# A change to a kernel

A Trainium2 kernel in raw Bass. Each change is traced through the code before it is run; then its result is given, and at the end why.

## The inputs

From the reference program:

~~~python
D_MODEL = 1024
BATCH = 1
SEQ = 512
DEPTH = 1
DEC_BATCH = 1
DEC_SEQ = 64
PAST_LEN = 512
CHUNK = 64
EPS = 1e-6
MIX_W = D_MODEL
SSD_W = MIX_W // 2
S5_W = MIX_W - SSD_W
SSD_HEAD_DIM = 64
SSD_HEADS = SSD_W // SSD_HEAD_DIM
SSD_GROUPS = 2
SSD_STATE = 128
CONV_K = 4
CONV_CH = SSD_W + 2 * SSD_GROUPS * SSD_STATE
S5_GROUP_CH = 16
S5_GROUPS = S5_W // S5_GROUP_CH
S5_STATE = 64
N_PROJ = SSD_W + CONV_CH + SSD_HEADS + S5_W
MEM_LEN = 256
X_HEADS = 4
X_HEAD_DIM = D_MODEL // X_HEADS
N_EXPERT_GROUPS = 4
EXPERTS_PER_GROUP = 8
N_EXPERTS = N_EXPERT_GROUPS * EXPERTS_PER_GROUP
TOP_K_INNER = 2
EXPERT_FF = 256
kernel_name = "hymba_ssd_s5_memxattn_hmoe_stream_step"
~~~

The reference program's inputs, by name, type and shape:

~~~text
x_prompt: float32 [1, 512, 1024]
x_sample: float32 [1, 64, 1024]
cache_conv: float32 [1, 1, 3, 1024]
state_ssd: float32 [1, 1, 8, 64, 128]
state_s5_re: float32 [1, 1, 32, 64]
state_s5_im: float32 [1, 1, 32, 64]
cache_mem_k: float32 [1, 1, 256, 4, 256]
cache_mem_v: float32 [1, 1, 256, 4, 256]
mem_prompt: float32 [1, 256, 1024]
norm_mix: float32 [1, 1024]
w_in: float32 [1, 1024, 2056]
conv_w: float32 [1, 4, 1024]
conv_b: float32 [1, 1024]
dt_bias: float32 [1, 8]
a_log: float32 [1, 8]
d_skip: float32 [1, 8]
ssd_norm: float32 [1, 512]
s5_a_re: float32 [1, 32, 64]
s5_a_im: float32 [1, 32, 64]
s5_log_dt: float32 [1, 32]
s5_b_re: float32 [1, 32, 64, 16]
s5_b_im: float32 [1, 32, 64, 16]
s5_c_re: float32 [1, 32, 16, 64]
s5_c_im: float32 [1, 32, 16, 64]
s5_d: float32 [1, 32, 16]
s5_w_glu: float32 [1, 512, 512]
w_out: float32 [1, 1024, 1024]
norm_x: float32 [1, 1024]
norm_mem: float32 [1, 1024]
w_q: float32 [1, 1024, 1024]
w_k: float32 [1, 1024, 1024]
w_v: float32 [1, 1024, 1024]
w_o: float32 [1, 1024, 1024]
norm_ffn: float32 [1, 1024]
w_router_group: float32 [1, 1024, 4]
b_router_group: float32 [1, 4]
w_router_expert: float32 [1, 1024, 4, 8]
b_router_expert: float32 [1, 4, 8]
w_gate: float32 [1, 32, 1024, 256]
w_up: float32 [1, 32, 1024, 256]
w_down: float32 [1, 32, 256, 1024]
norm_final: float32 [1024]
~~~

## The kernel

This version passes the check below. Parts that the changes do not touch are left out, as marked.

~~~python
from contextlib import ExitStack
import concourse.bass as bass
from concourse import mybir
ALU = mybir.AluOpType
ACT = mybir.ActivationFunctionType
AX = mybir.AxisListType
F32 = mybir.dt.float32
I32 = mybir.dt.int32
U32 = mybir.dt.uint32
P = 128
D = 1024
KD = D // P
NP, NS = 512, 64
T = NP + NS
TOK = [(0, 128), (128, 128), (256, 128), (384, 128), (512, 64)]
NT = len(TOK)
HALF = T // 2
EPS = 1e-6
SSD_W, S5_W = 512, 512
HEADS, HD, NST = 8, 64, 128
CONV_K, CONV_CH = 4, 1024
N_PROJ = 2056
COL_Z, COL_XBC, COL_DT, COL_U = 0, 512, 1536, 1544
GRP, GC, SN = 32, 16, 64
Q8 = 8
NJ = T // Q8
PAIRS = GRP // 2
SUP = NJ // 8
MEM, XH, XD = 256, 4, 256
NG, EG, NE, FF = 4, 8, 32, 256
CW = 256
SLOTS = 6
CONV_COLS = 3 + NP + 3 + NS
CONV_OUT = CONV_COLS - 3
SAMPLE_COL = NP + 3
XC = [0, 128, 256, 384, SAMPLE_COL]
CAP = 80
DEAL = 5 if CAP % 5 == 0 else 4
DB = 32
XS = 96
PASSES = -(-T // CAP)
SETS = 5
BODY = 4
SKIP = float(1 << 12)
FAR = -1e30
O_STEP = NT + 2
Q_FILL = {0: [(4, 0), (5, 0)], 1: [(6, 0)], 2: [(7, 0)], 3: [(4, 1)], 4: [(5, 1)], 5: [(6, 1)], 6: [(7, 1)]}
LATE = [4, 0, 1, 2, 3]
BY_PE = [1, 2, 3]
Q_FIRST = [(m, h) for m in range(4) for h in range(2)][1:]
TWO_PI = 6.283185307179586
PI_A, PI_B, PI_C = 6.28125, 0.0019350051879882812, 3.0199159819e-07
MAGIC = 12582912.0
IN = ["x_prompt", "x_sample", "cache_conv", "state_ssd", "state_s5_re", "state_s5_im",
      "cache_mem_k", "cache_mem_v", "mem_prompt", "norm_mix", "w_in", "conv_w", "conv_b", "dt_bias",
      "a_log", "d_skip", "ssd_norm", "s5_a_re", "s5_a_im", "s5_log_dt", "s5_b_re", "s5_b_im",
      "s5_c_re", "s5_c_im", "s5_d", "s5_w_glu", "w_out", "norm_x", "norm_mem", "w_q", "w_k", "w_v",
      "w_o", "norm_ffn", "w_router_group", "b_router_group", "w_router_expert", "b_router_expert",
      "w_gate", "w_up", "w_down", "norm_final"]
OUT = [("y_prompt", (1, NP, D)), ("y_sample", (1, NS, D)), ("conv_p", (1, 1, 3, CONV_CH)),
       ("ssd_p", (1, 1, HEADS, HD, NST)), ("s5_re_p", (1, 1, GRP, SN)), ("s5_im_p", (1, 1, GRP, SN)),
       ("mem_k_p", (1, 1, MEM, XH, XD)), ("mem_v_p", (1, 1, MEM, XH, XD)),
       ("conv_s", (1, 1, 3, CONV_CH)), ("ssd_s", (1, 1, HEADS, HD, NST)),
       ("s5_re_s", (1, 1, GRP, SN)), ("s5_im_s", (1, 1, GRP, SN))]
def plan_psum():
    plan = []
    def add(stage, who, *index):
        plan.append((stage, index, who))
    for t in range(2):
        for h in range(2):
            add("xT", "act", t, h)
    add("vec", "dve")
    add("s5par", "dve")
    for h in range(2):
        add("xT", "act", 2, h)
    for m in range(2):
        add("u", "act", m, 0)
    for t in (3, 4):
        for h in range(2):
            add("xT", "act", t, h)
    for m in range(2, 4):
        add("u", "act", m, 0)
# ... lines 83 to 113 left out
    def prep(c):
        add("tot", "act", c)
        add("cs", "act", c)
        for hg in range(2):
            add("seg", "act", c, hg)
        add("cb", "dve", c)
        add("xs", "dve", c)
        add("bt", "act", c)
# ... lines 122 to 162 left out
    def o_tile(t):
        if t >= 2:
            add("route", "dve", t - 2)
        if t >= 3:
            add("rank", "dve", t - 3)
        for h in range(2):
            add("o", "dve", t, h)
        if t >= 1:
            for h in range(2):
                add("fT", "act", t - 1, h)
# ... lines 173 to 193 left out
def build(nc, a, o):
    plan = plan_psum()
    job, rank, count = {}, {}, {"act": 0, "dve": 0}
    for j, (stage, index, who) in enumerate(plan):
        count[who] += 1
        job[(stage,) + index] = j
        rank[j] = (who, count[who])
    def dram(name, pattern, **k):
        return a[name].rearrange(pattern, **k)
    xf_dram = nc.dram_tensor("ffn_rows", (T, D), F32).ap()
    y2_dram = nc.dram_tensor("expert_rows", (2 * T, D), F32).ap()
    with ExitStack() as ctx:
        def sb(name, shape, dt=F32):
            return ctx.enter_context(nc.sbuf_tensor(name, shape, dt))
        def sem(name):
            return ctx.enter_context(nc.semaphore(name))
# ... lines 210 to 218 left out
        rows = sb("row_stage", [P, 3, D])
        ident = sb("ident", [P, P])
# ... lines 221 to 253 left out
        xT = act_a[:, :].rearrange("p (k t) -> p k t", k=KD)
# ... lines 255 to 257 left out
        def view(reg, off, *shape):
            n = 1
            for s in shape:
                n *= s
            v = reg[:, off:off + n]
            if len(shape) == 2:
                return v.rearrange("p (a b) -> p a b", a=shape[0])
            if len(shape) == 3:
                return v.rearrange("p (a b c) -> p a b c", a=shape[0], b=shape[1])
            if len(shape) == 4:
                return v.rearrange("p (a b c d) -> p a b c d", a=shape[0], b=shape[1], c=shape[2])
            return v
# ... lines 270 to 281 left out
        R = view(reg_r, 0, 2, PAIRS, 8, GC)
        G = view(reg_g, 0, 2, PAIRS, 9 * GC)
        WT = view(reg_t, 0, PAIRS, 2, P)
        Tm = view(reg_t, 0, GRP, P)
        U = view(reg_u, 2048, GRP, NJ)
# ... lines 287 to 289 left out
        SS = view(reg_r, 0, 2 * PAIRS, NJ + 1)
# ... lines 291 to 299 left out
        XDT = [view(r, 0, HEADS, HD) for r in ssd_buf]
        XDE = [view(r, 512, HEADS, HD) for r in ssd_buf]
        DU = [view(r, 1024, HEADS, P) for r in ssd_buf]
        MM = [view(r, 2048, HEADS, P) for r in ssd_buf]
        CB = [view(r, 3072, 2, P) for r in ssd_buf]
        BT = [view(r, 3328, 2, P) for r in ssd_buf]
        EC = [view(r, 3584, 4, P) for r in ssd_buf]
        acc = view(reg_t, 0, 4, P)
        xsd = [view(reg_t, 512, 4, P), view(reg_t, 1024, 4, P)]
        ST = [view(reg_t, 1536, HEADS * HD), view(reg_t, 2048, HEADS * HD)]
# ... lines 310 to 317 left out
        PR = [view(reg_r, 512 * i, 2, MEM) for i in range(2)]
        PT = [view(reg_r, 1024 + 512 * i, 4, P) for i in range(2)]
        H = view(reg_u, 0, NT, D)
        xg = [view(reg_r, 1024 * i, D) for i in range(2)]
        yo = [view(reg_r, 2048 + 1024 * i, D) for i in range(2)]
# ... lines 323 to 326 left out
            def __init__(self, reg, first, end):
                self.reg, self.at, self.end = reg, first, end
            def take(self, *shape):
                n = 1
                for k in shape:
                    n *= k
                v = view(self.reg, self.at, *shape)
                self.at += n
                assert self.at <= self.end
                return v
# ... lines 337 to 339 left out
        before = passing.take(NT, NE)
# ... lines 341 to 356 left out
        diag = rows[:, 0, :].rearrange("p (k t q) -> p k t q", k=2, t=4)
# ... lines 358 to 364 left out
        banks = [ctx.enter_context(nc.psum_tensor(f"bank{i}", [P, 512], F32)) for i in range(8)]
# ... lines 366 to 416 left out
        def down_block(b, blk, quarter):
            p0 = DB * 3 if quarter == 3 else DB * blk
            spot = blk if quarter == 3 else quarter
            n_ = min(CAP, DB * (blk + 1)) - DB * blk
            return banks[4 + 2 * b + spot // 2][p0:p0 + n_, CW * (spot % 2):CW * (spot % 2 + 1)]
        def norm_len(n):
            return staged[n][1] if n < NORM_H else TOK[(n - NORM_H) % NT][1]
        def regroup_u(eng, k):
            for g in range(8):
                eng.dma_start(U[GC * k:GC * (k + 1), g::8, :], uT[GC * g:GC * (g + 1), :, 7 - k, :]).then_inc(U_ready, 16)
        def bank_of(*key):
            return banks[job[key] % 8]
        def wait_filled(eng, *key):
            eng.wait_ge(filled, job[key] + 1)
            return bank_of(*key)
        def wait_emptied(eng, *key):
            who, n = rank[job[key]]
            eng.wait_ge(emptied[who], n)
# ... lines 435 to 448 left out
        CH_U, CH_Z, CH_XBC, CH_GLU, CH_KV, CH_OUT, CH_Q, CH_O = 0, 2, 4, 8, 9, 17, 21, 25
        NCH = len(chunks)
        assert NCH == CH_O + 4
        def slot(c):
            return ring[:, c % SLOTS, :, :]
        def wait_chunk(eng, c):
            eng.wait_ge(ring_loaded[c % SLOTS], 16 * (c // SLOTS + 1))
# ... lines 456 to 458 left out
        NORM_X, NORM_M, NORM_H, NORM_F, NORM_Y = 0, 5, 7, 12, 17
        ROW_SLOT = [0, 1, 2, 0, 1, 0, 1]
        ROW_TURN = [1, 1, 1, 2, 2, 3, 3]
        LAST = NE // 2 - 1
# ... lines 463 to 467 left out
        WSET = [[t1, ring_k[5], ring_k[0]], [c0, g0, c1], [g1, ring_k[1], ring_k[2]],
                [ring_k[3], ring_k[4], b0], [b1, a0, a1]]
        WRING = {(0, 1): 5, (0, 2): 0, (2, 1): 1, (2, 2): 2, (3, 0): 3, (3, 1): 4}
        WSEM = [[ring_loaded[WRING[s, part]] if (s, part) in WRING else more_loaded[3 * s + part]
                 for part in range(3)] for s in range(SETS)]
        WDENSE = {(s, part): len(range(WRING[s, part], NCH, SLOTS)) if (s, part) in WRING else 0
                  for s in range(SETS) for part in range(3)}
        PREFETCH = [(0, 1), (0, 2), (1, 1), (2, 0), (0, 0), (1, 0), (1, 2), (2, 1), (2, 2), (3, 0), (3, 1), (3, 2),
                    (4, 0), (4, 1), (4, 2)]
        def set_of(n):
            return 0 if n in (0, NE - 1) else 1 + (n - 1) % BODY
        def load_no(n):
            return (0 if n == 0 else 1) if set_of(n) == 0 else (n - 1) // BODY
        LOADS = [len([n for n in range(NE) if set_of(n) == s]) for s in range(SETS)]
        WFREE = {(s, part): chunk_end[max(c for c in range(NCH) if c % SLOTS == k)] for (s, part), k in WRING.items()}
# ... lines 483 to 488 left out
        def wait_expert_chunk(eng, part, n, i, p):
            s = set_of(n)
            eng.wait_ge(WSEM[s][part], 16 * LOADS[s] * p + 16 * i + 16 * (WDENSE[s, part] + load_no(n) + 1))
        def overflow_passes(eng, run_pass):
            eng.wait_ge(flag_ready, 1)
            over = eng.value_load(flag[0:1, 0:1], min_val=0, max_val=1)
            with eng.If(over > 0):
                with eng.Fori(1, PASSES) as p:
                    run_pass(p)
# ... lines 498 to 500 left out
        def _(sp):
            def load_rows(n):
                sp.dma_start(rows[0:staged[n][1], ROW_SLOT[n], :], staged[n][0]).then_inc(row_loaded[ROW_SLOT[n]], 16)
            def load_chunk(c):
                if c >= SLOTS:
                    wait_filled(sp, *chunk_end[c - SLOTS])
                dst = slot(c).rearrange("p (k c) n -> p k (c n)", c=2) if c == CH_GLU else slot(c)
                sp.dma_start(dst, chunks[c]).then_inc(ring_loaded[c % SLOTS], 16)
            def load_gain(g, name):
                src = a[name] if name == "norm_final" else a[name].rearrange("o d -> (o d)")
                sp.dma_start(gain[:, g, :], src.partition_broadcast(P)).then_inc(gain_loaded[g], 16)
# ... lines 512 to 522 left out
            for n in (3, 4):
                wait_filled(sp, "xT", n - 3, 1)
                load_rows(n)
            for ri, name in enumerate(("s5_c_re", "s5_c_im")):
# ... lines 527 to 576 left out
            def load_h(t):
                sp.dma_start(H[0:TOK[t][1], t, :], x_rows[t]).then_inc(h_loaded, 16)
# ... lines 579 to 587 left out
            def load_part(e, s, part):
                sp.dma_start(WSET[s][part], experts_of[part][bass.ds(e, 1), :, :]
                             .rearrange("e p n -> p (e n)")).then_inc(WSEM[s][part], 16)
            def reload(p, i, n, used_by):
                N = NE * p + BODY * i + used_by
                for part in range(3):
                    if part < 2:
                        sp.wait_ge(gu_done, N + 1)
                    else:
                        sp.wait_ge(dn_done, 2 * N + 2)
                    load_part(BODY * i + n, set_of(n), part)
# ... lines 599 to 617 left out
            def rows_scattered(p):
                first = p * (LAST + 1)
                for b in range(2):
                    sp.wait_ge(scattered[b], 16 * (first + LAST + 1))
                    sp.sem_inc(rows_seen, 1)
# ... lines 623 to 626 left out
            def sp_again(p):
                sp_pass(p)
                rows_scattered(p)
# ... lines 630 to 644 left out
        def _(pool):
            n = [0]
            def step(ins):
                n[0] += 1
                return ins.then_inc(pstep, 1)
            def sync():
                pool.wait_ge(pstep, n[0])
# ... lines 652 to 674 left out
            def over_c(v):
                return v[:, :, :].rearrange("p k q -> p q k").unsqueeze(3).to_broadcast([P, PAIRS, 9, GC])
            def over_k(v):
                return v.unsqueeze(2).to_broadcast([P, PAIRS, 9, GC])
# ... lines 679 to 722 left out
            for b in range(2):
                pool.memset(xg[b][0:XS], 0.0).then_inc(xg_zero, 1)
            pool.wait_ge(xg_zero, 2)
            for i in range(3):
                pool.wait_ge(f_stored[i], 16 * len(range(i, NT, 3)))
            def gather(n, i, p, reused=True):
                b, N = n % 2, NE * p + 2 * i + n
                if reused:
# ... lines 731 to 734 left out
                    pool.wait_ge(gx_copied, (NE - 2) * p + 2 * i + (n - 1))
                    pool.sem_inc(waits_done, 1)
                    rows_now = cur_x[0:CAP, b:b + 1]
                else:
                    rows_now = idx_x[0:CAP, n:n + 1]
                pool.indirect_dma_start(
                    out=xg[b][0:CAP], out_offset=None, in_=xf_dram[:, :],
                    in_offset=bass.IndirectOffsetOnAxis(ap=rows_now, axis=0),
                    bounds_check=T - 1, oob_is_err=False).then_inc(gathered[b], 16)
            def scatter(n, i, p, reused=True):
                b, N = n % 2, NE * p + 2 * i + n
                if reused:
                    pool.wait_ge(scattered[b], 16 * (NE // 2) * p + 16 * i + 16 * (n // 2))
                    pool.sem_inc(waits_done, 1)
                pool.tensor_copy(cur_y[0:CAP, b:b + 1], idx_y[0:CAP, bass.ds(2 * i + n, 1)]).then_inc(gy_copied, 1)
                pool.wait_ge(gy_copied, N + 1)
                pool.wait_ge(yo_act, N + 2)
                pool.wait_ge(yo_dve, N + 2)
                pool.sem_inc(waits_done, 1)
                pool.indirect_dma_start(
                    out=y2_dram[:, :], out_offset=bass.IndirectOffsetOnAxis(ap=cur_y[0:CAP, b:b + 1], axis=0),
                    in_=yo[b][0:CAP], in_offset=None,
                    bounds_check=2 * T - 1, oob_is_err=False).then_inc(scattered[b], 16)
            def pool_pass(p):
                again = not isinstance(p, int)
                pool.wait_ge(idx_ready, p + 1)
                pool.sem_inc(waits_done, 1)
                for n in range(3):
                    gather(n, 0, p, reused=n >= 2)
                for n in range(3):
                    gather(n + 3, 0, p)
                    scatter(n, 0, p, reused=again or n >= 2)
                with pool.Fori(0, (NE - 6) // 2) as i:
                    for n in range(3, 5):
                        gather(n + 3, i, p)
                        scatter(n, i, p)
                for n in range(NE - 3, NE):
                    scatter(n, 0, p)
                for b in range(2):
                    pool.wait_ge(scattered[b], 16 * (NE // 2) * p + 16 * (NE // 2))
                pool.sem_inc(pass_done, 1)
            pool_pass(0)
            overflow_passes(pool, pool_pass)
        @block.tensor
        def _(pe):
            def claim(*key):
                j = job[key]
                if j >= 8:
                    who, m = rank[j - 8]
                    pe.wait_ge(emptied[who], m)
                return banks[j % 8]
            def turn(out, in_):
                m = in_.shape[0]
                return pe.transpose(out, in_, ident[0:m, 0:m])
            def turn_rows(stage, t, first, L):
                for h in range(2):
                    ps = claim(stage, t, h)
                    if h == 0:
                        pe.wait_ge(normed, first + t + 1)
                    for k in range(4):
                        kk = 4 * h + k
                        s = ROW_SLOT[first + t] if first < NORM_H else t % 3
                        m = turn(ps[:, P * k:P * k + L], rows[0:L, s, P * kk:P * (kk + 1)])
                    m.then_inc(filled, 1)
            pe.wait_ge(ident_ready, 1)
            turn_rows("xT", 0, NORM_X, P)
            turn_rows("xT", 1, NORM_X, P)
            pe.wait_ge(consts, 1)
            pe.wait_ge(vec_loaded, 16 * VEC_LOADS)
            ps = claim("vec")
            for k in range(8):
                m = turn(ps[:, 9 * k:9 * k + 9], vec_rows[0:9, P * k:P * (k + 1)])
            m.then_inc(filled, 1)
            pe.wait_ge(par_loaded, 16 * PAR_LOADS)
            ps = claim("s5par")
            for k in range(5):
                turn(ps[:, 16 * k:16 * k + 16], p_rows[0:16, k, :])
            m = turn(ps[0:2 * GC, 80:96], s5d_rows[0:16, :])
            m.then_inc(filled, 1)
            turn_rows("xT", 2, NORM_X, P)
            def project_half(stage, c, mt, h, x):
                ps = claim(stage, mt, h)
                for k in range(KD):
                    m = pe.matmul(ps[:, 0:HALF], slot(c)[:, k, P * (mt % 2):P * (mt % 2 + 1)],
                                  x[:, k, HALF * h:HALF * (h + 1)], start=(k == 0), stop=(k == KD - 1))
                m.then_inc(filled, 1)
            def project(stage, first_chunk, m0, m1, x):
                for mt in range(m0, m1):
                    c = first_chunk + mt // 2
                    wait_chunk(pe, c)
                    for h in range(2):
                        project_half(stage, c, mt, h, x)
            def project_u(h, m0, m1):
                wait_emptied(pe, "xT", 2 + 2 * h, 1)
                for mt in range(m0, m1):
                    wait_chunk(pe, CH_U + mt // 2)
                    project_half("u", CH_U + mt // 2, mt, h, xT)
            project_u(0, 0, 2)
            turn_rows("xT", 3, NORM_X, P)
            turn_rows("xT", 4, NORM_X, NS)
            project_u(0, 2, 4)
            for ri in range(2):
# ... lines 837 to 841 left out
            project_u(1, 0, 4)
            project("z", CH_Z, 0, 4, xT)
            for b in range(8):
                ps = claim("wT", b)
# ... lines 846 to 877 left out
            def dt_part(t, k):
                (t0, L), p0, c0 = TOK[t], 32 * (t % 4), P * (t // 4)
                return pe.matmul(ps[p0:p0 + HEADS, c0:c0 + L], w_dt[:, k, :], xT[:, k, t0:t0 + L],
                                 start=(k == 0), stop=(k == KD - 1))
# ... lines 882 to 913 left out
            def y_turned(i):
                for h in range(2):
                    ps = claim("yT", i, h)
                    wait_emptied(pe, "y", i, 1)
                    for s in range(4):
                        m = turn(ps[:, NJ * s:NJ * (s + 1)], Yj[0:NJ, i % 2, 4 * h + s, :])
                    m.then_inc(filled, 1)
# ... lines 921 to 951 left out
            def prep(c):
# ... lines 953 to 957 left out
                pe.matmul(ps[0:L, 0:8], tri_gt[0:L, 0:L], da_v[0:L, c, :], start=True, stop=True)
                pe.matmul(ps[:, 8:16], ones[0:L, :], da_v[0:L, c, :], start=True, stop=True).then_inc(filled, 1)
                ps = claim("cs", c)
                for h in range(HEADS):
# ... lines 962 to 965 left out
                for hg in range(2):
                    ps = claim("seg", c, hg)
                    pe.wait_ge(du_ready, c + 1)
                    pe.matmul(ps[0:L, 0:4 * L], tri_gt[0:L, 0:L], DU[b][0:L, 4 * hg:4 * hg + 4, 0:L],
                              start=True, stop=True).then_inc(filled, 1)
                ps = claim("cb", c)
                if c == 0:
# ... lines 973 to 984 left out
                m.then_inc(filled, 1)
            def memory(stage, first_chunk, c):
                wait_chunk(pe, first_chunk + c)
                wait_emptied(pe, "memT", 1, 1)
                for t in range(2):
                    ps = claim(stage, c, t)
                    for k in range(KD):
                        m = pe.matmul(ps[:, 0:CW], mnT[:, k, P * t:P * (t + 1)], slot(first_chunk + c)[:, k, :],
                                      start=(k == 0), stop=(k == KD - 1))
                    m.then_inc(filled, 1)
# ... lines 995 to 1045 left out
            for t, (t0, L) in enumerate(TOK):
# ... lines 1047 to 1050 left out
                if t >= 3:
                    m.then_inc(filled, 1)
            def turn_k(stage, k_rows):
                for b in range(4):
                    ps = claim(stage, b)
                    for i in range(2):
                        for t in range(2):
                            kk = 2 * b + i
                            off = MEM * i + P * t
                            m = turn(ps[:, off:off + P], k_rows[:, t, P * kk:P * (kk + 1)])
                    m.then_inc(filled, 1)
            memory("k_mem", CH_KV + 4, 3)
            wait_emptied(pe, "k_mem", 3, 1)
            turn_k("kT", k_tok)
            def token_tile(stage, first_chunk, x, t, between=None):
                t0, L = TOK[t]
                if L == NS:
# ... lines 1068 to 1128 left out
            def turn_probs(n):
                L, b = TOK[n % NT][1], n % 2
                ps = claim("pT", n)
                pe.wait_ge(pn_ready, n + 1)
                heads = 1 if L == NS else 2
                for h in range(heads):
                    for k in range(2):
                        i = 2 * h + k
                        m = turn(ps[:, P * i:P * (i + 1)], PR[b][:, h, P * k:P * (k + 1)])
                m.then_inc(filled, 1)
# ... lines 1139 to 1144 left out
                    for dt_ in range(2):
                        i = 2 * h + dt_
                        d0 = P * (2 * (2 * hp + h) + dt_)
                        for k in range(2):
                            probs = PT[b][:, k, NS * h:NS * (h + 1)] if L == NS else PT[b][:, 2 * h + k, :]
                            m = pe.matmul(ps[:, P * i:P * i + L], v_tok[seq][:, k, d0:d0 + P], probs,
                                          start=(k == 0), stop=(k == 1))
                m.then_inc(filled, 1)
            def route_tile(t):
                t0, L = TOK[t]
                ps = claim("route", t)
                wait_emptied(pe, "fT", t, 1)
                for k in range(KD):
                    for half in range(L // HD):
                        m = pe.matmul(ps[HD * half:HD * (half + 1), 0:NG + NE],
                                      xT[:, k, t0 + HD * half:t0 + HD * (half + 1)], w_rt[:, k, :],
                                      start=(k == 0), stop=(k == KD - 1))
                m.then_inc(filled, 1)
            def rank_tile(t):
                L = TOK[t][1]
                ps = claim("rank", t)
                pe.wait_ge(ind_ready, t + 1)
                if t >= 1:
                    pe.matmul(ps[0:L, 0:NE], ones[:, 0:L], before[:, t, :], start=True, stop=False)
                for k in range(2):
                    m = pe.matmul(ps[0:L, 0:NE], tri_lt[0:L, 0:L], ind[k][0:L, t, :],
                                  start=(t == 0 and k == 0), stop=(k == 1))
                m.then_inc(filled, 1)
            def route_earlier(t):
                if t == 2:
                    pe.wait_ge(route_loaded, 64)
                if t >= 2:
                    route_tile(t - 2)
                if t >= 3:
                    rank_tile(t - 3)
            def o_tile(t):
                wait_emptied(pe, "pv", NT + t)
                if t < NT - 1:
                    route_earlier(t)
                token_tile("o", CH_O, mix, t, between=lambda: route_earlier(t))
                if t >= 1:
                    turn_rows("fT", t - 1, NORM_F, TOK[t - 1][1])
            for n in range(2 * NT + 1):
                if n >= 1:
# ... lines 1189 to 1192 left out
                for m, h in Q_FILL.get(n, ()):
                    wait_chunk(pe, CH_Q + m // 2)
                    project_half("q", CH_Q + m // 2, m, h, xT)
                if n >= O_STEP:
                    o_tile(n - O_STEP)
            o_tile(NT - 1)
            route_tile(NT - 2)
            turn_rows("fT", NT - 1, NORM_F, TOK[NT - 1][1])
            route_tile(NT - 1)
            for t in range(NT - 3, NT):
                rank_tile(t)
            def slot_table(ps, t):
                L = TOK[t][1]
                for k in range(2):
                    m = pe.matmul(ps[0:CAP, 0:2 * NE], oh[k][0:L, t, :], mv[k][0:L, t].rearrange("p v e -> p (v e)"),
                                  start=(t == 0 and k == 0), stop=(t == NT - 1 and k == 1))
                return m
            ps = claim("slots")
# ... lines 1211 to 1214 left out
            ps = claim("total")
            pe.matmul(ps[:, 0:NE], ones[:, :], before[:, NT - 1, :], start=True, stop=False)
            for k in range(2):
                m = pe.matmul(ps[:, 0:NE], ones[0:NS, :], ind[k][0:NS, NT - 1, :], start=False, stop=(k == 1))
# ... lines 1219 to 1221 left out
            def turn_x(pp, b):
                pe.wait_ge(gathered[b], 16 * pp + 16)
                for k in range(4):
                    m = turn(banks[b][:, CAP * k:CAP * (k + 1)], xg[b][0:CAP, 4 + k::KD])
                m.then_inc(turned_x, 1)
            def gate_up(N, n, i, p, reused=True):
                s, b = set_of(n), n % 2
                gate, up = [w.rearrange("p (k n) -> p k n", k=KD) for w in WSET[s][0:2]]
                pe.wait_ge(xT_act, N + 1)
                pe.wait_ge(xT_dve, N + 1)
                if reused:
                    pe.wait_ge(hid_ready, N)
                for part, (w, done) in enumerate(((gate, gate_done), (up, gu_done))):
                    wait_expert_chunk(pe, part, n, i, p)
                    for j in range(2):
                        for k in range(KD):
                            for half in range(2):
                                cols = slice(HD * half, HD * (half + 1))
                                m = pe.matmul(banks[2 + part][cols, CAP * j:CAP * (j + 1)], w[:, k, j::2][:, cols],
                                              xgT[b][:, k, 0:CAP], start=(k == 0), stop=(k == KD - 1))
                    m.then_inc(done, 1)
            def down_rows(N, n, i, p, reused=True):
                s, b = set_of(n), n % 2
                down = WSET[s][2]
                pe.wait_ge(hid_ready, N + 1)
                wait_expert_chunk(pe, 2, n, i, p)
                if reused:
                    pe.wait_ge(yo_act, N)
                    pe.wait_ge(yo_dve, N)
                for r in range(3):
                    for j in range(2):
                        for blk, quarter in [(0, r), (1, r), (2, r), (r, 3)]:
                            m = pe.matmul(down_block(b, blk, quarter), hid[b][:, j, DB * blk:min(CAP, DB * (blk + 1))],
                                          down[:, D * j + CW * quarter:D * j + CW * (quarter + 1)],
                                          start=(j == 0), stop=(j == 1))
                    if r > 0:
                        m.then_inc(dn_done, 1)
            def pe_pass(p):
                again = not isinstance(p, int)
                N0 = NE * p
                if again:
                    pe.wait_ge(oh_ready, p + NT)
                    for t in range(NT):
                        m = slot_table(banks[0], t)
                    m.then_inc(slots_filled, 1)
                pe.wait_ge(idx_ready, p + 1)
                turn_x(N0 // 2 if not again else p * (NE // 2), 0)
                gate_up(N0, 0, 0, p, reused=again)
                turn_x(p * (NE // 2), 1)
                down_rows(N0, 0, 0, p, reused=again)
                gate_up(N0 + 1, 1, 0, p)
                turns = (NE - 4) // BODY
                with pe.Fori(0, turns) as i:
                    for n in range(2, 2 + BODY):
                        turn_x(p * (NE // 2) + i * (BODY // 2) + n // 2, n % 2)
                        if n == 2:
                            down_rows(N0 + i * BODY + 1, BODY + 1, i - 1, p)
                        else:
                            down_rows(N0 + i * BODY + (n - 1), n - 1, i, p)
                        gate_up(N0 + i * BODY + n, n, i, p)
                for n in range(NE - 2, NE):
                    turn_x(p * (NE // 2) + n // 2, n % 2)
                    down_rows(N0 + n - 1, n - 1, 0, p)
                    gate_up(N0 + n, n, 0, p)
                down_rows(N0 + NE - 1, NE - 1, 0, p)
            pe_pass(0)
            overflow_passes(pe, pe_pass)
            pe.wait_ge(diag_ready, 2)
            for t in LATE:
                if t not in BY_PE:
                    continue
                pe.wait_ge(y2_loaded[t], 16)
                for h in range(2):
                    for k in range(2):
                        m = pe.matmul(banks[2 * t + h][:, :], diag[:, k, t, :], y2[t][:, k, 512 * h:512 * (h + 1)],
                                      start=(k == 0), stop=(k == 1))
                    m.then_inc(y2_mixed, 1)
        @block.scalar
        def _(act):
            flat = {"s5_a_re": 0, "s5_a_im": 1, "state_s5_re": 3, "state_s5_im": 4}
            for name, r in flat.items():
                v = a[name] if name[0:5] != "state" else a[name].rearrange("o b g n -> (o b) g n")
                act.dma_start(p_rows[0:16, r, :].rearrange("q (g n) -> q g n", g=2),
                              v.rearrange("o (q g) n -> (o q) g n", g=2)).then_inc(par_loaded, 16)
            act.dma_start(ld_rows[0:16, :], a["s5_log_dt"].rearrange("o (q g) -> (o q) g", g=2)).then_inc(par_loaded, 16)
            act.dma_start(s5d_rows[0:16, :], a["s5_d"].rearrange("o (q g) c -> (o q) (g c)", g=2)).then_inc(par_loaded, 16)
            def copy_out(dst, src, *key, scale=1.0, func=ACT.Copy):
                act.activation(dst, src, func, scale=scale).then_inc(emptied["act"], 1)
            def rstd(n):
                L = norm_len(n)
                act.wait_ge(ms_ready, n + 1 - NT)
                act.activation(stat[0:L, n, 16:17], stat[0:L, n, 15:16], ACT.Sqrt).then_inc(rstd_ready, 1)
            def turned(stage, t, dst, t0, L):
                for h in range(2):
                    ps = wait_filled(act, stage, t, h)
                    copy_out(dst[:, 4 * h:4 * h + 4, t0:t0 + L], ps[:, :].rearrange("p (k l) -> p k l", k=4)[:, :, 0:L])
            asks = [0]
            def small(out, in_, func, scale=1.0, last=True):
                if last:
                    asks[0] += 1
                act.activation(out, in_, func, scale=scale).then_inc(small_done, 1)
            def copy_u(mt, h):
                ps = wait_filled(act, "u", mt, h)
                copy_out(uT[:, mt, :, HALF // Q8 * h:HALF // Q8 * (h + 1)],
                         ps[:, 0:HALF].rearrange("p (j k) -> p k j", k=Q8))
            def x_rms(k):
                L = staged[k][1]
                act.wait_ge(row_loaded[ROW_SLOT[k]], 16 * ROW_TURN[k])
                act.activation(squares[k][0:L], rows[0:L, ROW_SLOT[k], :], ACT.Square, accum_out=stat[0:L, k, 14:15])\
                    .then_inc(x_squared, 1)
                act.wait_ge(x_squared, k + 1)
                act.activation(stat[0:L, k, 15:16], stat[0:L, k, 14:15], ACT.Sqrt, scale=1.0 / D,
                               bias=eps_col[0:L, :]).then_inc(rstd_ready, 1)
# ... lines 1335 to 1338 left out
            for t in range(3):
                turned("xT", t, xT, *TOK[t])
            x_rms(3)
            for ri, name in enumerate(("s5_b_re", "s5_b_im")):
# ... lines 1343 to 1393 left out
            def conv_silu(i):
                act.wait_ge(conv_sum, i + 1)
                act.activation(xbc[:, i, 0:NP], cv[i % 2][:, 0:NP], ACT.Silu)
                act.activation(xbc[:, i, SAMPLE_COL:CONV_OUT], cv[i % 2][:, SAMPLE_COL:CONV_OUT], ACT.Silu)\
                    .then_inc(conv_done, 1)
            def dt_values():
                act.wait_ge(small_loaded, 16 * SMALL_LOADS)
                act.wait_ge(small_ask, 4)
                act.activation(dtt[:, 2, 0:HEADS], a_lg[:, :], ACT.Exp)
                small(dtt[:, 1, :], dtt[:, 0, :], ACT.Exp, scale=-1.0)
                act.wait_ge(small_ask, 5)
                small(dtt[:, 4, :], dtt[:, 3, :], ACT.Ln)
# ... lines 1406 to 1448 left out
            def prep(c):
# ... lines 1450 to 1469 left out
                copy_out(BT[b][0:L], ps[0:L, 0:256].rearrange("p (g n) -> p g n", g=2))
            def copy_memory(stage, dst, c):
                for t in range(2):
                    ps = wait_filled(act, stage, c, t)
                    copy_out(dst[:, t, CW * c:CW * (c + 1)], ps[:, 0:CW])
            def store_memory(stage, src, name):
                wait_emptied(act, stage, 3, 1)
                act.dma_start(o[name].rearrange("a b m h d -> (a b m) (h d)").rearrange("(t q) n -> q t n", q=P), src)\
                   .then_inc(kv_stored, 16)
# ... lines 1479 to 1516 left out
            def copy_q(mt, h):
                ps = wait_filled(act, "q", mt, h)
                copy_out(mix[:, mt, HALF * h:HALF * (h + 1)], ps[:, 0:HALF], scale=XD ** -0.5)
# ... lines 1520 to 1523 left out
            def probs(n):
                L, b = TOK[n % NT][1], n % 2
                act.wait_ge(mx_ready, n + 1)
                if n >= 2:
                    act.wait_ge(filled, job[("pT", n - 2)] + 1)
                ps = bank_of("score", n)
                heads = 1 if L == NS else 2
                for h in range(heads):
                    m = act.activation(PR[b][:, h, :], ps[:, MEM * h:MEM * (h + 1)], ACT.Exp,
                                       bias=amax[:, n, h:h + 1], accum_out=asum[:, n, h:h + 1])
                m.then_inc(emptied["act"], 1)
            def o_tile(t):
# ... lines 1536 to 1538 left out
                else:
                    k = NORM_F + t
                    act.wait_ge(f_stored[t % 3], 16)
                    wait_filled(act, "fT", t - 3, 1)
                    wait_emptied(act, "o", t, 1)
                    act.activation(rows[0:L, t % 3, :], H[0:L, t, :], ACT.Square, accum_out=stat[0:L, k, 14:15])\
# ... lines 1545 to 1548 left out
                act.wait_ge(normed, NORM_F + t + 1)
                act.dma_start(xf_dram[t0:t0 + L, :], rows[0:L, t % 3, :]).then_inc(f_stored[t % 3], 16)
            for n in range(2 * NT + 1):
                if n >= 1:
# ... lines 1553 to 1573 left out
            def copy_x(pp, b):
                act.wait_ge(turned_x, 2 * pp + (b + 1))
                act.activation(xgT[b][:, 4:8, 0:CAP], banks[b][:, 0:4 * CAP].rearrange("p (k l) -> p k l", k=4), ACT.Copy)\
                    .then_inc(xT_act, 1)
            def act_expert(pp, b, last=False, reused=True):
                act.wait_ge(gate_done, 2 * pp + (b + 1))
                act.activation(gact[b].rearrange("p j l -> p (j l)"), banks[2][:, 0:2 * CAP], ACT.Silu)\
                    .then_inc(silu_done, 1)
                if not last:
                    copy_x(pp + b, 1 - b)
                act.wait_ge(dn_done, 4 * pp + (2 * b + 1))
                if reused:
                    act.wait_ge(scattered[b], 16 * pp)
                for blk in range(2):
                    act.activation(yo[b][DB * blk:DB * (blk + 1), 3 * CW:D], down_block(b, blk, 3), ACT.Copy)
                act.activation(yo[b][0:CAP, 0:512], banks[4 + 2 * b][0:CAP, :], ACT.Copy).then_inc(yo_act, 1)
            def act_pass(p):
                first = p * (LAST + 1)
                again = not isinstance(p, int)
                copy_x(first, 0)
                for b in range(2):
                    act_expert(first, b, reused=again)
                with act.Fori(1, LAST) as i:
                    for b in range(2):
                        act_expert(first + i, b)
                for b in range(2):
                    act_expert(first + LAST, b, last=(b == 1))
# ... lines 1601 to 1612 left out
        def _(dve):
            n = [0]
            def step(ins):
                n[0] += 1
                return ins.then_inc(dstep, 1)
            def sync():
                dve.wait_ge(dstep, n[0])
            def link(ins):
                step(ins)
                sync()
            def tt(out, x, y, op=ALU.mult):
                return dve.tensor_tensor(out, x, y, op)
            def copy_out(dst, src):
                dve.tensor_copy(dst, src).then_inc(emptied["dve"], 1)
            def stats(k, x, L):
                for h in range(2):
                    step(dve.bn_stats(stat[0:L, k, 6 * h:6 * h + 6], x[:, 512 * h:512 * (h + 1)]))
                sync()
                link(dve.bn_aggr(stat[0:L, k, 12:14], stat[0:L, k, 0:12]))
                link(dve.scalar_tensor_tensor(stat[0:L, k, 14:15], stat[0:L, k, 12:13], stat[0:L, k, 12:13],
                                              stat[0:L, k, 13:14], ALU.mult, ALU.add))
                link(dve.tensor_scalar(stat[0:L, k, 17:18], stat[0:L, k, 14:15], EPS, None, ALU.add))
                dve.reciprocal(stat[0:L, k, 15:16], stat[0:L, k, 17:18]).then_inc(ms_ready, 1)
            def scale_rows(k, out, x, g, L):
                dve.wait_ge(rstd_ready, k + 1)
                dve.scalar_tensor_tensor(out, x, stat[0:L, k, 16:17], gain[0:L, g, :], ALU.mult, ALU.mult)\
                    .then_inc(normed, 1)
            def row_stats(k):
                dve.wait_ge(row_loaded[ROW_SLOT[k]], 16 * ROW_TURN[k])
                stats(k, rows[0:staged[k][1], ROW_SLOT[k], :], staged[k][1])
            def row_scale(k, g):
                x = rows[0:staged[k][1], ROW_SLOT[k], :]
                scale_rows(k, x, x, g, staged[k][1])
            dve.wait_ge(gain_loaded[0], 16)
            for k in range(NT):
                L = staged[k][1]
# ... lines 1649 to 1683 left out
            def cmul(outr, outi, ar, ai, br, bi, t):
                step(tt(t[0], ar, br))
                step(tt(t[1], ai, bi))
                step(tt(t[2], ar, bi))
                step(tt(t[3], ai, br))
                sync()
                step(tt(outr, t[0], t[1], ALU.subtract))
                step(tt(outi, t[2], t[3], ALU.add))
                sync()
            def rep(v, m):
                return v.unsqueeze(1).to_broadcast([P, m, PAIRS])
# ... lines 1695 to 1718 left out
            def lam_k(v):
                return v[:, 0:8, :].rearrange("p k q -> p q k").unsqueeze(3).to_broadcast([P, PAIRS, 8, GC])
            def b_k(v):
                return v.unsqueeze(2).to_broadcast([P, PAIRS, 8, GC])
# ... lines 1723 to 1766 left out
            def lam8_step(dst, src, m):
                def wide(v, lo, hi):
                    return v[:, lo:hi].unsqueeze(2).to_broadcast([P, hi - lo, m])
                step(tt(h1[:, :, 0:m], src, wide(l8a, 0, 2 * PAIRS)))
                step(tt(h2[:, 0:PAIRS, 0:m], src[:, PAIRS:, :], wide(l8b, 0, PAIRS)))
                step(tt(h2[:, PAIRS:, 0:m], src[:, 0:PAIRS, :], wide(l8b, PAIRS, 2 * PAIRS)))
                sync()
                link(tt(h3[:, :, 0:m], h1[:, :, 0:m], h2[:, :, 0:m], ALU.add))
                link(tt(dst, dst, h3[:, :, 0:m], ALU.add))
            def add_skip():
                wait_emptied(dve, "tap")
                tap0 = tap[0:32, :, 0:GC]
                tt(tap0, tap0, dti[:, :].rearrange("p (q c) -> p q c", q=PAIRS), ALU.add).then_inc(tap_ready, 1)
            d = dtt
            def raw_dt():
                ps = wait_filled(dve, "dt")
                dve.wait_ge(small_loaded, 16 * SMALL_LOADS)
                for par in range(2):
                    half = slice(HD * par, HD * (par + 1))
                    step(dve.tensor_copy(dsk[half, :], dsk_rows[half, par::2]))
                link(dve.memset(d[:, 5, :], 0.0))
                raw = d[:, 5, :].rearrange("p (t h) -> p t h", t=NT)
                step(tt(raw[:, 0:4, :], ps[:, 0:32].rearrange("p (t h) -> p t h", t=4),
                        dt_b[:, :].unsqueeze(1).to_broadcast([P, 4, HEADS]), ALU.add))
                tt(raw[0:NS, 4, :], ps[0:NS, 32:40], dt_b[0:NS, :], ALU.add).then_inc(emptied["dve"], 1)
# ... lines 1792 to 1807 left out
            def pw(v):
                return v[:, 0:7, :].rearrange("p i q -> p q i").unsqueeze(2).to_broadcast([P, PAIRS, 7, 7])
            def carry(r):
                return SSc[:, PAIRS * r:PAIRS * (r + 1), 0:7, 7:8].to_broadcast([P, PAIRS, 7, 7])
# ... lines 1812 to 1826 left out
            link(dve.tensor_scalar(d[:, 3, :], d[:, 1, :], 1.0, None, ALU.add))
            dve.tensor_scalar(d[:, 6, :], d[:, 3, :], 1.0, None, ALU.subtract).then_inc(small_ask, 1)
            step(dve.tensor_scalar(d[:, 0, :], d[:, 3, :], 1.0, None, ALU.is_equal))
            sync()
# ... lines 1831 to 1928 left out
            def residual(stage, first, turned, g, t):
                L = TOK[t][1]
                for h in range(2):
                    ps = wait_filled(dve, stage, t, h)
                    x = H[0:L, t, 512 * h:512 * (h + 1)]
                    p0 = NS * h if L == NS else 0
# ... lines 1935 to 1939 left out
                else:
                    wait_emptied(dve, stage, t, 1)
                    stats(first + t, H[0:L, t, :], L)
                if t >= 3:
# ... lines 1944 to 1965 left out
            def choose(t):
                L = TOK[t][1]
# ... lines 1968 to 1992 left out
                link(dve.tensor_reduce(top, w, AX.X, ALU.max))
                dve.tensor_scalar(ind[1][0:L, t, :], w, top, None, ALU.is_equal).then_inc(ind_ready, 1)
                dve.wait_ge(ind_ready, t + 1)
                for k in range(2):
# ... lines 1997 to 2005 left out
            def place(t):
                L = TOK[t][1]
                ps = wait_filled(dve, "rank", t)
                for k in range(2):
                    step(tt(r_sel[0:L, :], ind[k][0:L, t, :], ps[0:L, 0:NE]))
# ... lines 2011 to 2014 left out
                m.then_inc(emptied["dve"], 1)
                wait_emptied(dve, "rank", t)
                for k in range(2):
                    m = dve.tensor_scalar(oh[k][0:L, t, :], slot_id[0:L, :], r_k[k][0:L, t, :], None, ALU.is_equal)
# ... lines 2019 to 2021 left out
            def o_tile(t):
                if t >= 2:
                    choose(t - 2)
                if t >= 3:
                    place(t - 3)
                residual("o", NORM_F, "fT", 1, t)
            routing_constants()
            dve.wait_ge(gain_loaded[1], 32)
            for n_ in range(2 * NT + 1):
                if n_ < 2 * NT:
                    heads, b = 1 if TOK[n_ % NT][1] == NS else 2, n_ % 2
                    ps = wait_filled(dve, "score", n_)
                    dve.tensor_reduce(amax[:, n_, 0:heads], ps[:, 0:MEM * heads].rearrange("p (h m) -> p h m", h=heads),
                                      AX.X, ALU.max, negate=True).then_inc(mx_ready, 1)
                    wait_emptied(dve, "score", n_)
                    link(dve.reciprocal(arec[:, n_, 0:heads], asum[:, n_, 0:heads]))
# ... lines 2038 to 2049 left out
            for t in range(NT - 3, NT):
                place(t)
            def turn_half(n, i, p, half, reused=True):
                b = n % 2
                if half == 0:
# ... lines 2055 to 2065 left out
            def dve_hidden(n, i, p):
                b = n % 2
                dve.wait_ge(silu_done, NE * p + 2 * i + (n + 1))
                dve.wait_ge(gu_done, NE * p + 2 * i + (n + 1))
                tt(hid[b].rearrange("p j l -> p (j l)"), gact[b].rearrange("p j l -> p (j l)"),
                   banks[3][:, 0:2 * CAP]).then_inc(hid_ready, 1)
            def dve_rows(n, i, p, reused=True):
                b = n % 2
                dve.wait_ge(dn_done, 2 * NE * p + 4 * i + (2 * n + 2))
                if reused:
                    dve.wait_ge(scattered[b], 16 * (NE // 2) * p + 16 * i + 16 * (n // 2))
                dve.tensor_copy(yo[b][DB * 2:CAP, 3 * CW:D], down_block(b, 2, 3))
                dve.tensor_copy(yo[b][0:CAP, 2 * CW:3 * CW], banks[5 + 2 * b][0:CAP, 0:CW]).then_inc(yo_dve, 1)
            def expert_gates():
                step(tt(r_d, r_m2, r_m1, ALU.subtract))
# ... lines 2081 to 2083 left out
                wait_emptied(dve, "total")
                dve.tensor_scalar(flag[:, :], r_out, float(CAP), None, ALU.is_gt).then_inc(flag_ready, 1)
                dve.wait_ge(route_done, 1)
                link(dve.tensor_reduce(r_gs, r_gl, AX.X, ALU.add))
# ... lines 2088 to 2098 left out
            def dve_pass(p):
                first = p * (LAST + 1)
                again = not isinstance(p, int)
                if again:
                    dve.wait_ge(pass_done, p)
                    dve.tensor_scalar(slot_id, slot_id, float(CAP), None, ALU.add).then_inc(table_step, 1)
                    dve.wait_ge(table_step, p)
                    for k in range(2):
# ... lines 2107 to 2145 left out
            def combine(n):
                t = LATE[n]
                L = TOK[t][1]
# ... lines 2149 to 2156 left out
                dve.scalar_tensor_tensor(H[0:L, t, :], y2[t][0:L, 0, :], gates[0:L, 0, t:t + 1], H[0:L, t, :],
                                         ALU.mult, ALU.add).then_inc(y2_added, 1)
                dve.wait_ge(y2_added, [u for u in LATE if u not in BY_PE].index(t) + 1)
                dve.scalar_tensor_tensor(H[0:L, t, :], y2[t][0:L, 1, :], gates[0:L, 1, t:t + 1], H[0:L, t, :],
                                         ALU.mult, ALU.add).then_inc(h_final, 1)
            def final_rows(n):
                t = LATE[n]
                L, k = TOK[t][1], NORM_Y + t
                dve.wait_ge(rstd_ready, NORM_Y + n + 1)
                link(dve.reciprocal(stat[0:L, k, 16:17], stat[0:L, k, 15:16]))
                dve.scalar_tensor_tensor(y2[t][0:L, 1, :], H[0:L, t, :], stat[0:L, k, 16:17], gain[0:L, 0, :],
                                         ALU.mult, ALU.mult).then_inc(y_normed, 1)
# ... lines 2169 to 2174 left out
def kernel(**inputs):
# ... lines 2176 to 2180 left out
    for name in IN:
        x = np.ascontiguousarray(inputs[name])
        arrays[f"in_{name}"] = x
        a[name] = nc.dram_tensor(f"in_{name}", x.shape, mybir.dt.from_np(x.dtype), kind="ExternalInput").ap()
    for name, shape in OUT:
        o[name] = nc.dram_tensor(f"out_{name}", shape, F32, kind="ExternalOutput").ap()
# ... lines 2187 to 2190 left out
~~~

## The check

Each version is built for the chip and then run in the instruction-level simulator with its race detector on. The run must end, and the outputs must be finite and agree with the reference within bounds. A version can fail by a data race, a semaphore race, a deadlock, NaN or inf, wrong values, a read of memory that it has not written, or a refusal by the build. The simulator fills memory that was never written with NaN and refuses most reads of bytes that still belong to an earlier tile. The race detector takes semaphore waits and drains, with what follows from them, as order. Queue order serves between TensorE's matmuls and transposes, except in the row-tile case below; on another engine it does not order a compute instruction's write after an earlier compute instruction's read, whatever the distance. It also counts as data races, when nothing orders them, two engines on one PSUM bank and 32-partition quadrant, reads included; two matmuls from different row tiles of one tiling mode into one bank and quadrant; and two Pool instructions in which different Q7 cores both read or both write the same 16 partitions, the cores being counted from each operand's start partition. A wait on an engine's compute instruction covers its earlier compute instructions. Most reads of SBUF or PSUM bytes last written under another tensor's name are refused, padding included.

## Change 1, to the kernel above

~~~diff
--- before.py
+++ after.py
@@ -753,7 +753,7 @@
                 pool.sem_inc(waits_done, 1)
                 pool.indirect_dma_start(
                     out=y2_dram[:, :], out_offset=bass.IndirectOffsetOnAxis(ap=cur_y[0:CAP, b:b + 1], axis=0),
-                    in_=yo[b][0:CAP], in_offset=None,
+                    in_=yo[b][0:CAP], in_offset=None, compute_op=ALU.add,
                     bounds_check=2 * T - 1, oob_is_err=False).then_inc(scattered[b], 16)
             def pool_pass(p):
                 again = not isinstance(p, int)
~~~

### Trace

1. The diff has one hunk, in `scatter`. The `pool.indirect_dma_start` that writes `yo[b][0:CAP]` to `y2_dram` at the rows in `cur_y[0:CAP, b:b + 1]` gains `compute_op=ALU.add`. It touches the DRAM tensor `expert_rows`, (2 * T, D) = (1152, 1024) F32, and the SBUF source `yo[0]`/`yo[1]`. Shapes, the bound `2 * T - 1` = 1151, `scattered[b]` and all waits stay as they were.

2. Is the operand legal? The transfer is issued by `pool`. The Trainium skill's DMA page ties per-element accumulate to SWDGE, that is, to GpSimd, and names accumulate-add among the forms of an indirect scatter. Source and destination are both F32: `yo` comes from views with the default `F32`, and `y2_dram` is declared `F32`. No cast and no transpose is combined with the add. Nothing printed gives the build a reason to refuse it.

3. Which bytes does the instruction now access? Before, each in-bounds row of `y2_dram` was only written by the scatter. Now each element of that row is read, `yo` is added and the sum is written. The destination has become an input, so its earlier contents matter.

4. Who writes `y2_dram` before the first scatter? Its declaration is `y2_dram = nc.dram_tensor("expert_rows", (2 * T, D), F32).ap()`, with no `kind="ExternalInput"`. It is therefore internal and no host array fills it. In the printed lines the only writer is `out=y2_dram[:, :]` in `scatter` itself. `xf_dram` is a different tensor, filled by `act.dma_start(xf_dram[t0:t0 + L, :], ...)`. The printed memsets are `pool.memset(xg[b][0:XS], 0.0)`, on gather buffers in SBUF, and the `d[:, 5, :]` one. Could a left-out line zero `expert_rows`? `kernel` and `sp_pass` are partly left out and cannot be inspected. A plain scatter needs no prior zero, and clearing 1152 x 1024 x 4 = 4,718,592 bytes would have served nothing in the passing code if every row is scattered.

5. First trip by hand: `pool_pass(0)` gathers 0, 1, 2, then gather(3) and `scatter(0, 0, 0, reused=False)`. Here b = 0 and N = 0. It copies `idx_y[0:80, 0]` to `cur_y[0:80, 0]`, waits `gy_copied >= 1`, `yo_act >= 2` and `yo_dve >= 2`, then issues. The thresholds N + 2 = 2 depend on the initial part of these counters, in lines not seen; the change leaves them alone. Each valid row r of this scatter becomes old(r) + yo. At that moment no scatter has run, so old(r) is the content of never-written DRAM. The simulator fills that with NaN, and NaN + yo is NaN.

6. Middle and last trips: n = 3 and 4 in the `Fori(0, 13)` body, then n = 29, 30, 31. The 32 experts offer 32 * 80 = 2560 slots for 2 * 576 = 1152 token/choice rows; the constant `SKIP` = 4096, beyond bound 1151, suggests unused slots are dropped by `oob_is_err=False`. With one row per token and choice, each row is met once, so every addition starts from unwritten contents. Even a row met twice would keep its NaN.

7. Are accumulates racing among themselves? `scatter(n)` waits only for `scattered[b]` of n - 2, so n = 3 may be in flight with n = 2. The skill's DMA page warns that an accumulate loses writes landing between its read and write, but only on the same bytes. Two experts hold different token/choice rows, so the in-bounds rows would be disjoint. A detector that took the whole tensor as the destination would already see two unordered writers without the add. The index construction is partly left out, so a race report stays a smaller possibility.

8. Does the NaN reach an output? The rows come back as `y2[t]`. `combine` multiplies `y2[t][0:L, 0, :]` by `gates` and adds `H`; the PE path does `pe.matmul(banks[2 * t + h][:, :], diag[:, k, t, :], y2[t][:, k, ...])`. A gate scales NaN to NaN, and `final_rows` then normalises H for `y_prompt` and `y_sample`. Nothing printed masks it.

9. Semaphores and hangs: `.then_inc(scattered[b], 16)` is unchanged, and the totals 16 * 16 = 256 per b at the end of a pass still hold. No wait was added or removed, so no deadlock follows from the hunk.

10. Weighing: the certain fault on every schedule in the printed lines is accumulation onto `expert_rows`, which nothing seen initialises. It shows as NaN from the first scatter onward. Classifying it as an unwritten read is the nearest alternative; a race report comes next, and a pass would need an unseen zeroing. The forecast is NaN on the way to the outputs.

Verdict before the run: it produces NaN or inf (chance of passing: 5 in 100).

### Result

The version produced NaN or inf.

~~~text
NonfiniteError: expert_rows has 131072 nan elements, 100%
~~~

## Trying a fix

Steps 4, 5 and 10 found it: the new `compute_op=ALU.add` reads unwritten `expert_rows`. The message's 131072 equals 128 * 1024, all NaN. The repair must zero all 1152 rows before any scatter; `xg[0]` already holds 96 zero rows, and 12 * 96 = 1152.

~~~diff
--- before.py
+++ after.py
@@ -208,4 +208,5 @@
         def sem(name):
             return ctx.enter_context(nc.semaphore(name))
+        y2_zeroed = sem("y2_zeroed")
         ring = sb("weight_ring", [P, SLOTS, 8, CW])
         act_a = sb("act_a", [P, KD * T])
@@ -724,4 +725,7 @@
                 pool.memset(xg[b][0:XS], 0.0).then_inc(xg_zero, 1)
             pool.wait_ge(xg_zero, 2)
+            for r in range(0, 2 * T, XS):
+                pool.dma_start(y2_dram[r:r + XS, :], xg[0][0:XS]).then_inc(y2_zeroed, 16)
+            pool.wait_ge(y2_zeroed, 16 * (2 * T // XS))
             for i in range(3):
                 pool.wait_ge(f_stored[i], 16 * len(range(i, NT, 3)))
~~~

Twelve disjoint copies zero rows 0 to 1151, and `pool` waits for 192 before any gather reuses `xg[0]` or any scatter adds. One more semaphore is needed. Neighbouring scatters remain unordered; their valid rows should be disjoint, as the passing plain scatters suggest, but a detector stricter about the added reads could report a race. That is the main remaining risk. Chance of passing: 80 in 100.

The patched version passed the check.

The pass confirms that zeroed rows give the scatters a valid start, and that no race was reported between neighbouring adds; the patched version was not run on a chip. The patch cures the fault and keeps the accumulate. It gives up an overlap: `gather` 1, into `xg[1]`, now also waits for copies that read `xg[0]`. Disjoint valid rows remain a guess, since the index construction is left out.

## Why change 1 failed

The rule is the code's plus the check's: an accumulate reads its destination, and this destination had no initial value. The DMA page of the Trainium skill agrees, saying that a row repeated in one accumulate-add scatter ends as its initial value plus exactly one addend. Before the change the plain copy overwrote each row, so its old content did not matter.

On a chip (not run) the sums would include whatever the DRAM held, so the outputs would be harmed, not necessarily by NaN.

The trace in hindsight. The forecast was right, by the true cause. Steps 4 and 5 decided it. Two steps are false as worded. Step 4 calls `sp_pass` partly left out, but none of its body is printed. Step 7: "waits only for `scattered[b]` of n - 2"; `scatter` also waits `gy_copied` for N + 1 and `yo_act` and `yo_dve` for N + 2, and the first two scatters of the first pass skip the `scattered[b]` wait. Its conclusion that n = 3 may be in flight with n = 2 still holds. Step 4's lack of zeroing and step 8's return path through `y2[t]` rested on left-out lines; the message settles the first. On step 7's race doubt: the patched version keeps the accumulate and those waits, and its run reported no race.

To carry over. When a DMA write is turned into an accumulate, look first for what gives every element it adds to its intended start value, because a destination that a plain copy merely overwrote becomes an input.
